# A change to a kernel

A Trainium2 kernel in raw Bass. Each change is traced through the code before it is run; then its result is given, and at the end why.

## The inputs

From the reference program:

~~~python
D_MODEL = 1024
BATCH = 1
SEQ = 256
DEPTH = 2
HEAD_DIM = 64
BRANCH_WIDTH = D_MODEL
N_BRANCH = 3
SSM_INNER = BRANCH_WIDTH
SSM_HEAD_DIM = 64
SSM_HEADS = SSM_INNER // SSM_HEAD_DIM
SSM_GROUPS = 4
SSM_HEADS_PER_GROUP = SSM_HEADS // SSM_GROUPS
SSM_STATE = 128
SSM_CONV_DIM = SSM_INNER + 2 * SSM_GROUPS * SSM_STATE
CONV_WIDTH = 4
SSD_CHUNK = 128
SWA_HEADS = BRANCH_WIDTH // HEAD_DIM
SWA_KV_HEADS = 4
SWA_GROUP = SWA_HEADS // SWA_KV_HEADS
SWA_WINDOW = 128
SWA_BLOCK = 128
FOX_HEADS = BRANCH_WIDTH // HEAD_DIM
FOX_BLOCK = 128
ROPE_THETA = 10000.0
NORM_EPS = 1e-6
IN_SIZES = (SSM_CONV_DIM, SSM_INNER, SSM_HEADS,
            SWA_HEADS * HEAD_DIM, SWA_KV_HEADS * HEAD_DIM, SWA_KV_HEADS * HEAD_DIM, BRANCH_WIDTH,
            FOX_HEADS * HEAD_DIM, FOX_HEADS * HEAD_DIM, FOX_HEADS * HEAD_DIM, FOX_HEADS, BRANCH_WIDTH,
            N_BRANCH * D_MODEL)
N_IN = sum(IN_SIZES)
DEPTH_2 = 1
MEM_LEN = 256
SSM_WIDTH = 512
SSM_GROUP = 16
SSM_STATE_2 = 64
def setup_inputs(seed=0):
    out = dict(first_inputs(seed))
    for name, value in second_inputs(seed + 1).items():
        if name != "x":
            out[name + "_2"] = value
    return out
def setup_inputs(seed=0):
    import zlib
    import numpy as np
    out = dict(_drawn_inputs(seed))
    spreads = {}
    factors = {'sinks': 3.731,
     'g_mem_2': 8.0,
     'lam_re_2': 64.0,
     'log_dt_2': 173.504,
     'c_im_2': 28.816,
     'g_q_2': 26.126,
     'g_k_2': 35.378,
     'g_qm_2': 6.594,
     'g_km_2': 7.961,
     'b_group_2': 52.976,
     'b_expert_2': 36.951,
     'lam_im_2': 8.0,
     'b_re_2': 8.0,
     'b_im_2': 8.0,
     'c_re_2': 8.0,
     'w_glu_2': 4.385,
     'g_ffn_2': 6.909}
    for name, (base, spread) in spreads.items():
        noise = np.random.default_rng([zlib.crc32(name.encode()), seed]).standard_normal(out[name].shape)
        drawn = base * np.exp(spread * noise) if base else spread * noise
        out[name] = __import__('jax').numpy.asarray(drawn.astype(out[name].dtype))
    for name, factor in factors.items():
        out[name] = (out[name] * factor).astype(out[name].dtype)
    return out
~~~

## The kernel

This version passes the check below. Parts that the changes do not touch are left out, as marked.

~~~python
from contextlib import ExitStack
from dataclasses import dataclass
import numpy as np
import concourse.bass as bass
from concourse import mybir
F32 = mybir.dt.float32
F32R = mybir.dt.float32r
BF16 = mybir.dt.bfloat16
I32 = mybir.dt.int32
ALU = mybir.AluOpType
ACT = mybir.ActivationFunctionType
AX = mybir.AxisListType.X
ADD, SUB, MUL, MAX, MIN = ALU.add, ALU.subtract, ALU.mult, ALU.max, ALU.min
P = 128
D = 1024
S = 256
T = S // P
KD = D // P
# ... lines 19 to 23 left out
LAYERS = 2
AHEAD = 3
PK = 2
CH = 512
EPS = 1e-6
NEG = -1e30
XBC, ZA, DT, KV, ZB = 0, 2048, 3072, 4112, 4624
NARROW = 32
QB, CQ, CK, CV, CF, CZ, GATES = 3088, 5648, 6672, 7696, 8720, 8736, 9760
N_IN = GATES + 3 * D
HEADS, HD = 16, 64
# ... lines 35 to 42 left out
EXP, FF = 32, 512
NGRP, EPG = 4, 8
MORE = 3
# ... lines 46 to 49 left out
RING, LOOK = 8, 6
SKIP = 1048576.0
MAMBA = [2, 2, 2, 2, 1] * 2 + [1, 3, 1, 1, 1] + [1] * 9 + [1]
# ... lines 53 to 58 stand in the diff
UNITS, UNITS_DSA, UNITS_MEM = ([(t, h) for t in range(T) for h in range(0, n, 2)] for n in (HEADS, 8, 4))
def weave(main, side, n_main, shares):
    total, due, given = sum(shares), 0, 1
    next(main)
    for share in shares:
        next(side)
        due += share
        while given < n_main and given * total < due * n_main:
            next(main)
            given += 1
    for _ in main:
        pass
def run(steps):
    for _ in steps:
        pass
def braid(main, **sides):
    for side, pieces in BRAID:
        next(sides[side])
        for _ in range(pieces):
            next(main)
    for _ in main:
        pass
def idle(n):
    for _ in range(n):
        yield
def bc(ap, n):
    return ap.unsqueeze(2).to_broadcast([ap.shape[0], ap.shape[1], n])
# ... lines 86 to 88 left out
    def __call__(self, sem, by=1):
# ... lines 90 to 93 left out
        self.engine, self.sem, self.n = engine, sem, {}
        self.last = None
    def did(self, inst, sem=None, value=None):
        sem = self.sem if sem is None else sem
        if value is None:
            value = self.n.get(sem.name, 0) + 1
        self.n[sem.name] = value
        inst.then_inc(sem, 1)
        self.last = (sem, value)
    def prev(self):
        sem, value = self.last
        self.engine.wait_ge(sem, value)
class Banks:
    def __init__(self, slots):
        self.slots, self.at = slots, 0
# ... lines 109 to 112 left out
class Split:
# ... lines 114 to 118 left out
    heads: object = None
    col0: object = None
# ... lines 121 to 126 stand in the diff
    lhs: tuple
    src: object
# ... lines 129 to 135 left out
    split: object = None
    needs: object = None
# ... lines 138 to 143 stand in the diff
        starts = {}
        def sb(name, cols, dt=F32):
            starts[name] = -(-nc.sbuf_base // 32) * 32
            return ctx.enter_context(nc.sbuf_tensor(name, [P, cols], dt))
        def over_tile(name, cols, tile, skip=0, dt=F32R):
            return nc.alloc_sbuf_tensor_at(name, [P, cols], dt, offset=starts[tile] + 4 * skip)
# ... lines 150 to 162 stand in the diff
            sem(n) for n in ("squares_summed", "rs_guess", "tanh_made", "half_made", "gates_hi_made", "cum_made", "exp_abs", "a_made", "sink_exp", "ya_squared", "exp_soft",
# ... lines 164 to 166 left out
        masks_made, gates_lo, normed_made, split_made, conv_ready, adt_ready, xds_ready, lhs_ready, m_ready = (
            sem(n) for n in ("masks_made", "gates_lo_made", "normed_made", "split_made", "conv_ready", "adt_ready", "xds_ready", "lhs_ready", "m_ready"))
# ... lines 169 to 177 left out
        consts = sb("consts", 1280)
        small_cols = sb("small_cols", d["cols"].shape[1])
        x_t = sb("x", T * D)
        h_hi, h_lo = sb("h_hi", KD * S, F32R), sb("h_lo", KD * S, F32R)
        y_hi, y_lo = sb("y_hi", KD * S, F32R), sb("y_lo", KD * S, F32R)
        merged = sb("merged", T * D)
        R = [sb(f"r{i}", T * D) for i in range(11)]
# ... lines 185 to 191 stand in the diff
        idbf = sb("ident_bf16", P, BF16)
        maskbf = sb("masks_bf16", 3 * P, BF16)
# ... lines 194 to 196 left out
        bank_all = ctx.enter_context(nc.psum_tensor("bank", [P, 8 * CH], F32))
        banks = [bank_all[:, i * CH:(i + 1) * CH] for i in range(8)]
        ident, upto, ones_gt = consts[:, 0:128], consts[:, 128:256], consts[:, 256:512]
# ... lines 200 to 202 left out
        def tok(ap):
            return ap.rearrange("p (t c) -> p t c", t=T)
        def by_k(ap, k):
            return ap.rearrange("p (k s) -> p k s", k=k)
        cosT, sinT = tok(consts[:, 896:960]), tok(consts[:, 960:1024])
        x3, m3 = tok(x_t[:, :]), tok(merged[:, :])
        hT = tuple(by_k(a[:, :], KD) for a in (h_hi, h_lo))
# ... lines 210 to 212 left out
        spare = [over_tile(f"spare{i}", T * D, f"w_hi{i}", 0, F32) for i in range(4)] + [over_tile(f"spare_{n}", T * D, n, 0, F32) for n in ("h_lo", "y_lo")]
        at = [0]
# ... lines 215 to 224 stand in the diff
        narrow = tok(stat(T * NARROW))
# ... lines 226 to 230 left out
        ang, sn2, cs2, tmp2, n2 = (stat(64) for _ in range(5))
# ... lines 232 to 237 stand in the diff
        red_g, red_e = stat(T), stat(T * NGRP)
# ... lines 239 to 248 left out
        def split(tag, src, pair, n_k, ready=None, heads=None, col0=None, whole=False):
            scaled_splits[0] += col0 is not None and not whole
            return Split(tag, src, pair, n_k, ready, heads, col0, scaled_splits[0], whole)
        def cols_of(tag, w, c0, n, dst3, dcol, kind="plain", scale=None, lhs=hT, whole=False):
            got = []
            for o in range(0, n, CH):
                m = min(CH, n - o)
                got.append(Chunk((tag, o // CH), lhs, w[:, c0 + o:c0 + o + m], KD, m, kind,
                                 dst=lambda t, o=o, m=m: dst3[:, t, dcol + o:dcol + o + m], scale=scale, whole=whole))
            return got
        def mix_of(tag, y3, n_k, wg, wp, bias, first, lhs=None, **ready):
# ... lines 260 to 270 left out
        def out_of(tag, w, ready, whole=False, scale=None):
# ... lines 272 to 276 left out
        xbc = [tok(R[0][:, :]), tok(R[1][:, :])]
        za, kvb, qb, zb = tok(R[2][:, :]), tok(R[7][:, 0:D]), tok(R[6][:, :]), tok(R[8][:, :])
        cq, ck, cv, zc = (tok(R[i][:, :]) for i in range(4))
        y_a, y_b, y_c = (tok(R[i][:, :]) for i in (5, 8, 3))
        normed = tok(R[9][:, :])
# ... lines 282 to 295 left out
        cum = over_tile("cum", S, "r10", D)[:, :]
        mem3, memT = tok(R[7][:, :]), by_k(R[5][:, :], KD)
# ... lines 298 to 311 stand in the diff
            e["window"] = (cols_of(("cq", l), w, CQ, D, cq, 0, scale=HD ** -0.5)
# ... lines 313 to 320 left out
        kmv = tok(R[4][:, :])
        u3 = tok(R[5][:, 0:D])
        qk = tok(R[6][:, :])
# ... lines 324 to 340 left out
            tile = R[{"mem": 7, "ssm": 5}[tag]]
# ... lines 342 to 366 left out
        def n_pieces(chunks):
            return sum(c.n_k // c.pk for c in chunks)
# ... lines 369 to 391 left out
        ht = [tok(over_tile(f"ht_{n}", T * D, f"r{2 + i}")[:, :]) for i, n in enumerate(("hi", "lo"))]
        xt = [tuple(by_k(over_tile(f"xt_{n}{i}", KD * 2 * P, f"r{4 + 2 * i + j}")[:, :], KD) for j, n in enumerate(("hi", "lo"))) for i in range(2)]
# ... lines 394 to 423 left out
        def tensor_program(e):
# ... lines 425 to 434 left out
                return b, banks[b]
# ... lines 436 to 443 stand in the diff
                    done.then_inc(full[b], 1)
            def blocks_of(y3, n_k):
                return [y3[:, t, k * P:(k + 1) * P] for t in range(T) for k in range(n_k)]
            def do_split(s):
                if s.heads is not None:
                    await_drained(("pv", s.heads) + last_pv[s.heads])
# ... lines 450 to 455 stand in the diff
                else:
                    e.wait_ge(split_made, 4 * s.order)
# ... lines 458 to 476 left out
            def dense(chunks):
                for c in chunks:
# ... lines 479 to 511 left out
                    got = [take(bulk, (c.name, t)) for t in range(T)]
                    if c.bias is not None:
# ... lines 514 to 523 stand in the diff
                            for k in range(PK):
# ... lines 525 to 534 left out
            def attention(tag, units, heads, dv, keys_of, products, rest, v_of, p_buf, pT_buf):
                per_bank = min(CH // dv, heads)
                filled = {}
                for i in range(len(units) + 2):
                    if i < len(units):
# ... lines 540 to 548 stand in the diff
                        t, h0 = units[i - 1]
# ... lines 550 to 578 left out
            def mamba(l):
# ... lines 580 to 614 left out
                for n in range(len(todo) + 1):
# ... lines 616 to 633 left out
                        done.then_inc(full[b], 1)
# ... lines 635 to 640 stand in the diff
                yield
                transposes(("kT", l), blocks_of(k_flat, KVH))
                yield
                await_drained(("kT", l, 1))
# ... lines 645 to 653 stand in the diff
            def forget(l):
# ... lines 655 to 668 left out
                await_drained(("cum", l))
# ... lines 670 to 679 stand in the diff
                yield
                e.wait_ge(normed_made, nx(normed_made, T))
                transposes(("memT",), blocks_of(normed, KD))
# ... lines 683 to 688 stand in the diff
                await_split(s)
            def sparse():
# ... lines 691 to 704 left out
# ... lines 705 to 713 stand in the diff
# ... lines 714 to 717 left out
# ... lines 718 to 724 stand in the diff
# ... lines 725 to 763 left out
            def moe():
# ... lines 765 to 806 left out
                for x in range(BLOCKS + 1):
                    for i in range(units_in(x)):
# ... lines 809 to 838 left out
                        if x == 0 and i == 7:
# ... lines 840 to 855 stand in the diff
            run(dense(e2["kmv"]))
# ... lines 857 to 872 left out
        def vector_program(v):
# ... lines 874 to 876 left out
            def await_full(key):
                b, n = acc[key]
                v.wait_ge(full[b], n)
                return b, n, banks[b]
            def await_drained(key):
                b, n = acc[key]
                v.wait_ge(drained[b], n)
            def tt(out_, a, b, op, sem=None, value=None):
                o.did(v.tensor_tensor(out_, a, b, op), sem, value)
            def ts(out_, a, s1, s2, op0, op1=None, sem=None, value=None):
                o.did(v.tensor_scalar(out_, a, s1, s2, op0) if op1 is None else v.tensor_scalar(out_, a, s1, s2, op0, op1), sem, value)
            def stt(out_, a, s1, b, op0, op1, sem=None, value=None):
                o.did(v.scalar_tensor_tensor(out_, a, s1, b, op0, op1), sem, value)
# ... lines 890 to 901 left out
            def rms_factor():
                parts, ss, r, tmp = nrm
                v.wait_ge(squares_summed, nx(squares_summed))
                o.did(v.tensor_reduce(ss, parts.rearrange("p (t h) -> p t h", h=2), AX, ADD))
                o.prev()
                rsqrt(r, ss, 1.0 / D, tmp)
                return r
            def normalize(src3, dst3):
# ... lines 910 to 915 stand in the diff
                if s.whole:
                    for g, (dst,), k in groups if s.col0 is not None else ():
                        b, n, bank = await_full(("split", s.tag, g))
# ... lines 919 to 937 left out
            def evict(c):
                for t in range(T if c.out != "turned" else 0):
                    if c.out == "silu":
                        e_t = scratch[n_silu[0] % 2]
                        n_silu[0] += 1
                        v.wait_ge(tanh_made, nx(tanh_made))
# ... lines 944 to 950 stand in the diff
# ... lines 951 to 975 left out
            def feed(upto):
                while n_fed[0] <= min(upto, n_halved - 1):
                    n = n_fed[0]
                    n_fed[0] += 1
                    v.wait_ge(w_hi, n + 1)
                    tt(halves(n)[1], raw_of(n), halves(n)[0].bitcast(F32), SUB, w_lo)
            def dense(chunks):
                for c in chunks:
                    if c.split is not None:
                        do_split(c.split)
                    for k0 in range(0, c.n_k, c.pk):
                        feed(n_piece[0] + AHEAD)
                        n_piece[0] += 1
                        if k0 + c.pk == c.n_k:
                            evict(c)
                        yield
# ... lines 992 to 1556 left out
            def moe():
# ... lines 1558 to 1601 left out
                for t in range(T):
                    v.wait_ge(in_y[t], 16)
                    yt = R[2 + t][:, :].rearrange("p (c d) -> p c d", c=2)
# ... lines 1605 to 1628 stand in the diff
            v.wait_ge(in_final, 16)
# ... lines 1630 to 1645 left out
        def scalar_program(a):
# ... lines 1647 to 1653 stand in the diff
                a.wait_ge(full[b], n)
                return b, banks[b]
            def await_drained(key):
                b, n = acc[key]
                a.wait_ge(drained[b], n)
            def feed(upto):
                while n_fed[0] <= min(upto, n_halved - 1):
                    n = n_fed[0]
                    n_fed[0] += 1
                    a.wait_ge(in_raw[n % 6], 16 * (n // 6 + 1))
                    if n >= 4:
                        a.wait_ge(*used_at[n - 4])
                    a.copy(halves(n)[0], raw_of(n)).then_inc(w_hi, 1)
            def rsqrt(r, x):
                a.wait_ge(var_made, nx(var_made))
# ... lines 1669 to 1682 stand in the diff
                    for g, (dst,), k in groups_of(s) if s.col0 is None else ():
                        b, bank = await_full(("split", s.tag, g))
# ... lines 1685 to 1696 left out
            def evict(c):
                if c.out == "turned":
# ... lines 1699 to 1701 left out
                    a.copy(c.dst, bank[0:c.n, 0:S]).then_inc(drained[b], 1)
                    return
# ... lines 1704 to 1718 stand in the diff
                        a.activation(c.dst(t), bank[:, :], ACT.Tanh, scale=0.5).then_inc(drained[b], 1)
                    elif c.out == "gate":
                        if gate_free[t] is not None:
                            a.wait_ge(*gate_free[t])
# ... lines 1723 to 1729 stand in the diff
# ... lines 1730 to 1737 left out
            def dense(chunks):
                for c in chunks:
                    if c.split is not None:
                        do_split(c.split)
                    for k0 in range(0, c.n_k, c.pk):
                        feed(n_piece[0] + AHEAD)
                        n_piece[0] += 1
                        if k0 + c.pk == c.n_k:
                            evict(c)
                        yield
# ... lines 1748 to 1756 left out
            def exp_of_abs(r):
                a.wait_ge(abs_made, nx(abs_made))
                a.activation(r, r, ACT.Exp, scale=-1.0).then_inc(exp_abs, 1)
            def mamba(l):
                for half in range(2):
# ... lines 1762 to 1768 stand in the diff
# ... lines 1769 to 1799 left out
            def attention(tag, units, heads, dv, keys_of, p_buf, pT_buf, stats_of, sink=False):
# ... lines 1801 to 1803 left out
                for i in range(len(units) + 2):
# ... lines 1805 to 1816 left out
                    if i >= 2 and sink:
                        t, h0 = units[i - 2]
                        for j in range(2):
                            g = (t, (h0 + j) // per_bank)
                            filled[g] = filled.get(g, 0) + 1
                            if filled[g] == per_bank:
                                c = t * heads + g[1] * per_bank
                                a.wait_ge(sink_sum, nx(sink_sum))
                                a.activation(es_b[:, c:c + per_bank], es_b[:, c:c + per_bank], ACT.Exp).then_inc(sink_exp, 1)
                    yield
# ... lines 1827 to 1832 stand in the diff
# ... lines 1833 to 1908 left out
            def moe():
# ... lines 1910 to 1919 left out
                for x in range(BLOCKS + 1):
                    for i in range(units_in(x)):
# ... lines 1922 to 1941 left out
                        if x < BLOCKS and i == 5:
                            b, n = acc[("gate", x)]
                            a.wait_ge(m_used, first_unit(x) + 4)
                            a.activation(by_k(hid[x % 2], 4), apart(banks[b][:, :], 4), ACT.Silu).then_inc(drained[b], 1)
                b, n = acc[("down", BLOCKS - 1, 0)]
# ... lines 1947 to 1968 stand in the diff
            rms_factor(x3, normed2)
# ... lines 1970 to 1982 left out
        def pool_program(g):
# ... lines 1984 to 1993 stand in the diff
                        if c.bias is not None:
# ... lines 1995 to 2035 left out
        def sync_program(s):
            n_piece, n_fed = [0], [0]
            def feed(upto):
                while n_fed[0] <= min(upto, len(pieces) - 1):
                    n = n_fed[0]
                    n_fed[0] += 1
                    if n >= 6 + n_halved:
                        s.wait_ge(*used_at[n - 6])
                    elif n >= 6:
                        s.wait_ge(w_lo, n - 5)
                    s.dma_start(raw_of(n), pieces[n][0]).then_inc(in_raw[n % 6], 16)
            def dense(chunks):
                for c in chunks:
                    for k0 in range(0, c.n_k, c.pk):
                        feed(n_piece[0] + AHEAD + 2)
                        n_piece[0] += 1
                        yield
# ... lines 2053 to 2075 left out
            def ssm():
                yield
                for u in range(8):
# ... lines 2079 to 2089 left out
                        s.dma_start(R[0][:, :].rearrange("p (k n) -> p k n", k=4), d["w_glu"].rearrange("(k p) n -> p k n", p=P)).then_inc(in_glu, 16)
# ... lines 2091 to 2100 stand in the diff
                    for m in range(LAYERS):
                        s.dma_start(gates_raw[:, m * G:(m + 1) * G], d["rows"][:, ROWS1[m] + 80:ROWS1[m] + 80 + 3 * D].rearrange("a (p g) -> p (a g)", p=P)).then_inc(in_gates, 16)
# ... lines 2103 to 2168 left out
    pos = np.arange(S, dtype=np.float32)
    inv = (np.float32(10000.0) ** (-np.arange(0, HD, 2, dtype=np.float32) / np.float32(HD))).astype(np.float32)
# ... lines 2171 to 2182 left out
def kernel(**inputs):
# ... lines 2184 to 2188 left out
    cols, at = [], []
# ... lines 2190 to 2201 left out
    rows, rat = [], []
# ... lines 2203 to 2229 left out
    thin = np.concatenate([a["w_in"][:, :, c:c + 16] for c in (DT, CF)], 2)
# ... lines 2231 to 2235 left out
    feed, d = {}, {}
    for n, v in arrays.items():
        v = np.ascontiguousarray(v)
# ... lines 2239 to 2245 stand in the diff
    r = run(nc, [feed], core_ids=[0])
    return r.results[0]["out_x"].reshape(1, S, D)
~~~

## The check

Each version is built for the chip and then run in the instruction-level simulator with its race detector on. The run must end, and the outputs must be finite and agree with the reference within bounds. A version can fail by a data race, a semaphore race, a deadlock, NaN or inf, wrong values, a read of memory that it has not written, or a refusal by the build. The simulator fills memory that was never written with NaN and refuses most reads of bytes that still belong to an earlier tile.

## Change 1, to the kernel above

~~~diff
--- before.py
+++ after.py
@@ -53,6 +53,7 @@
 WINDOW = [3, 1, 3, 1, 1, 1] + [1] * 18 + [1]
 FORGET = [1, 1] + [1] * 18 + [1]
 PREPARE = [1, 4, 3] + [1, 1, 1, 1, 1, 1, 2, 2] * 2 + [1]
+FIRST, NEXT = [2, 3, 4], [23, 1]
 BRAID = [("S", 4), ("S", 2), ("S", 2), ("C", 4), ("S", 2), ("C", 0), ("C", 3), ("S", 3), ("C", 3), ("S", 2), ("C", 0), ("C", 1), ("C", 0),
          ("S", 2), ("C", 0), ("C", 1), ("M", 2), ("C", 0), ("C", 1), ("S", 2), ("C", 0), ("C", 1), ("C", 0), ("M", 1), ("S", 1),
          ("M", 1), ("M", 1), ("M", 0), ("M", 1), ("S", 0), ("M", 0), ("M", 0), ("S", 0)]
@@ -121,6 +122,7 @@
     order: int = 0
     whole: bool = False
     scale: object = None
+    halved: bool = False
 @dataclass
 class Chunk:
     name: tuple
@@ -138,6 +140,7 @@
     whole: bool = False
     pk: int = PK
     gate: object = None
+    halved: object = None
 def build(nc, d, out):
     ctx = ExitStack()
     with ctx:
@@ -150,13 +153,15 @@
         def sem(name):
             return ctx.enter_context(nc.semaphore(name))
         own_act, own_dve, own_pool = sem("act"), sem("dve"), sem("pool")
-        in_consts, in_x, in_rows, in_mem, in_pos = (sem("in_" + n) for n in ("consts", "x", "rows", "mem", "pos"))
+        in_ident, in_consts, in_cols, in_rows, in_mem, in_pos = (sem("in_" + n) for n in ("ident", "consts", "cols", "rows", "mem", "pos"))
+        in_x = [sem(f"in_x{i}") for i in range(2)]
         in_rows2, in_final, in_glu, in_router, stored = (sem(n) for n in ("in_rows2", "in_final", "in_glu", "in_router", "stored"))
         in_raw = [sem(f"in_raw{i}") for i in range(6)]
         in_bias = [sem(f"in_bias{i}") for i in range(2)]
         in_gates, gates_stored = sem("in_gate_bias"), sem("gate_bias_stored")
         in_b, in_c = ([sem(f"in_{n}{i}") for i in range(2)] for n in ("b_quarter", "c_quarter"))
         w_hi, w_lo, w_used, bias_used = sem("w_hi_made"), sem("w_lo_made"), sem("w_used"), sem("bias_used")
+        factor_made, inverse_ready = sem("factor_made"), sem("inverse_ready")
         full = [sem(f"full{i}") for i in range(8)]
         drained = [sem(f"drained{i}") for i in range(8)]
         squares_summed, rs_guess, tanh_made, half_made, gates_hi, cum_made, exp_abs, a_made, sink_exp, ya_squared, exp_soft, trig_made, dt5_made, rad_made, gelu_tanh, glu_tanh, gate_silu = (
@@ -185,7 +190,7 @@
         w_raw = sb("w_raw", 6 * PK * CH)
         w_halves = [(sb(f"w_hi{i}", PK * CH, F32R), sb(f"w_lo{i}", PK * CH, F32R)) for i in range(4)]
         bias_rows = [sb(f"bias{i}", CH) for i in range(2)]
-        small = sb("small", 1856)
+        small = sb("small", 1888)
         picks = sb("picks", 17, F32R)
         rows = sb("rows", 80)
         scratch = [sb(f"scratch{i}", CH) for i in range(4)]
@@ -215,10 +220,15 @@
         def stat(n):
             a = small[:, at[0]:at[0] + n]
             at[0] += n
-            if at[0] > 1856:
+            if at[0] > 1888:
                 raise ValueError("statistics area is full")
             return a
         nrm = (stat(2 * T), stat(T), stat(T), stat(T))
+        row_r, row_q, row_h, row_inv = (stat(T) for _ in range(4))
+        at[0] += -at[0] % 8
+        inv_at = at[0]
+        inv3 = stat(3 * T)
+        inv_halves = over_tile("inv_halves", 3 * T, "small", inv_at)[:, :]
         dt, adt, z_a, q_a, z_f, q_f = (tok(stat(32)) for _ in range(6))
         lf2 = tok(stat(T * 64))
         lf = lf2[:, :, 0:16]
@@ -232,6 +242,8 @@
         sn3, cs3 = tok(sn2), tok(cs2)
         dt5, rad, th, thn, tht, c5, s5, nr, ni, fr5, fi5, den = (stat(ST) for _ in range(12))
         wc, ws = [c5] + [stat(ST) for _ in range(7)], [s5] + [stat(ST) for _ in range(7)]
+        at[0] += -at[0] % 8
+        inverse = over_tile("inverse", S, "small", at[0])[0:3, :]
         head_stats, mem_stats = ([stat(T * n) for _ in range(3)] for n in (9, 8))
         wi_all, top8 = stat(4 * T), stat(8 * T)
         lg, le = stat(T * NGRP), stat(T * EXP)
@@ -298,14 +310,17 @@
         G = 3 * D // P
         gates_raw = merged[:, 0:LAYERS * G]
         gates_half = [over_tile(f"gates_{n}", LAYERS * G, "merged", (i + 1) * P)[:, :] for i, n in enumerate(("hi", "lo"))]
-        bias_halves = [over_tile(f"bias_halves{i}", CH, f"bias{i}")[0:2, :] for i in range(2)]
+        bias_halves = [over_tile(f"bias_halves{i}", CH, f"bias{i}")[0:3, :] for i in range(2)]
         L = []
         for l in range(LAYERS):
             w, wp, gb, g0, c = d["w_in"][l], d["w_proj"][l], d["gate_rows"], l * 3 * D, COLS1[l]
             e = {}
-            e["h"] = split(("h", l), normed, hT, KD, col0=c["norm"])
+            e["h"] = split(("h", l), x3, hT, KD, col0=c["norm"])
+            e["h"].halved = True
             thin = Chunk(("narrow", l), hT, d["w_narrow"][l], KD, NARROW, "turned", dst=scratch[0][0:NARROW, 0:S], pk=KD)
-            e["first"] = [thin] + cols_of(("xbc0", l), w, XBC, D, xbc[0], 0)
+            xbc0 = cols_of(("xbc0", l), w, XBC, D, xbc[0], 0)
+            xbc0[0].halved = e["h"]
+            e["first"] = [xbc0[0], thin, xbc0[1]]
             e["mamba"] = (cols_of(("xbc1", l), w, XBC + D, D, xbc[1], 0) + cols_of(("za", l), w, ZA, D, za, 0, "silu")
                           + cols_of(("qb", l), w, QB, D, qb, 0, scale=HD ** -0.5) + cols_of(("kv", l), w, KV, CH, kvb, 0)
                           + cols_of(("zb", l), w, ZB, D, zb, 0, "silu"))
@@ -436,8 +451,8 @@
             def await_drained(key):
                 b, n = acc[key]
                 e.wait_ge(drained[b], n)
-            def transposes(key, blocks, width=4):
-                for g, b0 in enumerate(range(0, len(blocks), width)):
+            def transposes(key, blocks, width=4, first=0):
+                for g, b0 in enumerate(range(0, len(blocks), width), first):
                     b, bank = take(work, key + (g,))
                     for j, blk in enumerate(blocks[b0:b0 + width]):
                         done = e.transpose(bank[0:blk.shape[1], j * P:(j + 1) * P], blk, ident)
@@ -450,6 +465,8 @@
                 if s.ready is not None:
                     e.wait_ge(*s.ready)
                 transposes(("split", s.tag), blocks_of(s.src, s.n_k), min(4, s.n_k))
+            def split_half(s, half):
+                transposes(("split", s.tag), [s.src[:, t, k * P:(k + 1) * P] for t in range(T) for k in range(4 * half, 4 * half + 4)], 4, 2 * half)
             def await_split(s):
                 if s.col0 is None or s.whole:
                     await_drained(("split", s.tag, T * s.n_k // min(4, s.n_k) - 1))
@@ -514,10 +531,12 @@
                         slot = n_bias[0] % 2
                         n_bias[0] += 1
                         e.wait_ge(in_bias[slot], 16 * ((n_bias[0] + 1) // 2))
-                        for b, bank in got:
-                            done = e.matmul(bank[:, 0:c.n], picks[0:2, 16:17].to_broadcast([2, P]), bias_halves[slot][:, 0:c.n], start=True, stop=False)
+                        for t, (b, bank) in enumerate(got):
+                            done = e.matmul(bank[:, 0:c.n], inverse[:, t * P:(t + 1) * P], bias_halves[slot][:, 0:c.n], start=True, stop=False)
                         done.then_inc(bias_used, 1)
                     for k0 in range(0, c.n_k, c.pk):
+                        if c.halved is not None and k0 in (0, 4):
+                            e.wait_ge(split_made, 4 * c.halved.order - 2 + k0 // 2)
                         n, hi, lo = next_piece()
                         ends = k0 + PK == c.n_k
                         for t, (b, bank) in enumerate(got):
@@ -540,9 +559,9 @@
                         t, h0 = units[i]
                         keys = keys_of(t)
                         got = [take(score_banks, ("sc", tag, i, j)) for j in range(2)]
-                        last = [products(h0 + j, t, got[j][1][:, 0:keys], rest is None) for j in range(2)]
-                        if rest is not None:
-                            last = [rest(h0 + j, t, got[j][1][:, 0:keys]) for j in range(2)]
+                        last = [products(h0 + j, t, got[j][1][:, 0:keys], not rest) for j in range(2)]
+                        for added in rest:
+                            last = [added(h0 + j, t, got[j][1][:, 0:keys]) for j in range(2)]
                         for j in range(2):
                             last[j].then_inc(full[got[j][0]], 1)
                     if 1 <= i <= len(units):
@@ -635,6 +654,8 @@
                     yield
                 yield
             def window(l):
+                e.wait_ge(inverse_ready, l + 1)
+                transposes(("inv", l), [inv3[:, 3 * t:3 * t + 3] for t in range(T)])
                 yield from idle(4)
                 e.wait_ge(rope_ready, 2 * (l + 1))
                 transposes(("qT", l), blocks_of(q_rot, KD))
@@ -645,9 +666,9 @@
                 def products(h, t, dst, alone):
                     keys, par = (t + 1) * P, HD * (h % 2)
                     return e.matmul(dst, qT[par:par + HD, h // 2, t * P:(t + 1) * P], kT_b[par:par + HD, h // KVH, 0:keys], start=True, stop=alone)
-                def rest(h, t, dst):
+                def masks(h, t, dst):
                     return e.matmul(dst, idbf[:, :], causal_mask if t == 0 else window_mask, start=False, stop=True)
-                yield from attention(("b", l), UNITS, HEADS, HD, lambda t: (t + 1) * P, products, rest,
+                yield from attention(("b", l), UNITS, HEADS, HD, lambda t: (t + 1) * P, products, (masks,),
                                      lambda h, b: kvb[:, b, 256 + (h // 4) * HD:256 + (h // 4 + 1) * HD],
                                      [R[4][:, 0:CH], R[4][:, CH:2 * CH]], [R[4][:, 2 * CH:3 * CH], R[4][:, 3 * CH:4 * CH]])
                 yield
@@ -670,10 +691,11 @@
                 def products(h, t, dst, alone):
                     keys, par = (t + 1) * P, HD * (h % 2)
                     return e.matmul(dst, qT[par:par + HD, h // 2, t * P:(t + 1) * P], kT_c[par:par + HD, h // 2, 0:keys], start=True, stop=alone)
-                def rest(h, t, dst):
-                    e.matmul(dst, picks[:, h:h + 1].to_broadcast([P, P]), cum[:, 0:(t + 1) * P], start=False, stop=False)
+                def sums(h, t, dst):
+                    return e.matmul(dst, picks[:, h:h + 1].to_broadcast([P, P]), cum[:, 0:(t + 1) * P], start=False, stop=False)
+                def masks(h, t, dst):
                     return e.matmul(dst[:, t * P:(t + 1) * P], idbf[:, :], causal_mask, start=False, stop=True)
-                yield from attention(("c", l), UNITS, HEADS, HD, lambda t: (t + 1) * P, products, rest, lambda h, b: cv[:, b, h * HD:(h + 1) * HD],
+                yield from attention(("c", l), UNITS, HEADS, HD, lambda t: (t + 1) * P, products, (sums, masks), lambda h, b: cv[:, b, h * HD:(h + 1) * HD],
                                      [R[4][:, 0:CH], R[4][:, CH:2 * CH]], [R[4][:, 2 * CH:3 * CH], R[4][:, 3 * CH:4 * CH]])
                 yield
             def prepare():
@@ -683,6 +705,26 @@
                 yield
                 for _ in PREPARE[2:]:
                     yield
+            def first(l):
+                if l == 0:
+                    e.wait_ge(in_ident, 16)
+                    e.wait_ge(in_x[0], 16 * T)
+                    split_half(L[l]["h"], 0)
+                yield
+                if l == 0:
+                    e.wait_ge(in_x[1], 16 * T)
+                else:
+                    for t in range(T):
+                        await_drained(((("out", l - 1), 1), t))
+                split_half(L[l]["h"], 1)
+                yield
+                yield
+            def next_norm(l):
+                yield
+                for t in range(T):
+                    await_drained(((("out", l - 1), 0), t))
+                split_half(L[l]["h"], 0)
+                yield
             def norm_split(s):
                 e.wait_ge(normed_made, nx(normed_made, T))
                 do_split(s)
@@ -705,9 +747,9 @@
                 def products(h, t, dst, alone):
                     par = 64 * (h % 2)
                     return e.matmul(dst, aT[par:par + 64, h // 2, t * P:(t + 1) * P], aT[par:par + 64, 4, :], start=True, stop=alone)
-                def rest(h, t, dst):
+                def masks(h, t, dst):
                     return e.matmul(dst, idbf[:, :], selmask[:, t * S:(t + 1) * S], start=False, stop=True)
-                yield from attention("dsa", UNITS_DSA, 8, HD, lambda t: S, products, rest, lambda h, b: qk[:, b, 576:640],
+                yield from attention("dsa", UNITS_DSA, 8, HD, lambda t: S, products, (masks,), lambda h, b: qk[:, b, 576:640],
                                      [R[9][:, 0:CH], R[9][:, CH:2 * CH]], [R[9][:, 2 * CH:3 * CH], R[9][:, 3 * CH:4 * CH]])
             def memory():
                 yield
@@ -718,7 +760,7 @@
                 await_drained(("kTm", 1))
                 def products(h, t, dst, alone):
                     return e.matmul(dst, qT_m[:, h, t * P:(t + 1) * P], kT_m[:, h, :], start=True, stop=alone)
-                yield from attention("mem", UNITS_MEM, 4, 128, lambda t: S, products, None, lambda h, b: kmv[:, b, CH + h * 128:CH + (h + 1) * 128],
+                yield from attention("mem", UNITS_MEM, 4, 128, lambda t: S, products, (), lambda h, b: kmv[:, b, CH + h * 128:CH + (h + 1) * 128],
                                      [R[9][:, 0:CH], R[9][:, CH:2 * CH]], [R[9][:, 2 * CH:3 * CH], R[9][:, 3 * CH:4 * CH]])
             def ssm():
                 await_drained((("u2", 0), 1))
@@ -840,16 +882,15 @@
                             rows_of(0)
                         if x % 2 and i == 11 and q < PAIRS:
                             rows_of(q)
-            e.wait_ge(in_consts, 32)
             for l in range(LAYERS):
-                norm_split(L[l]["h"])
-                run(dense(L[l]["first"]))
+                weave(dense(L[l]["first"]), first(l), n_pieces(L[l]["first"]), FIRST)
+                e.wait_ge(in_consts, 16)
                 e.wait_ge(masks_made, 1)
                 weave(dense(L[l]["mamba"]), mamba(l), n_pieces(L[l]["mamba"]), MAMBA)
                 weave(dense(L[l]["window"]), window(l), n_pieces(L[l]["window"]), WINDOW)
                 weave(dense(L[l]["forget"]), forget(l), n_pieces(L[l]["forget"]), FORGET)
                 if l < LAYERS - 1:
-                    run(dense(L[l]["last"]))
+                    weave(dense(L[l]["last"]), next_norm(l + 1), n_pieces(L[l]["last"]), NEXT)
                 else:
                     weave(dense(L[l]["last"]), prepare(), n_pieces(L[l]["last"]), PREPARE)
             await_drained(("memT", 3))
@@ -910,6 +951,30 @@
                 r = rms_factor()
                 for t in range(T):
                     ts(dst3[:, t, :], src3[:, t, :], r[:, t:t + 1], None, MUL, sem=normed_made)
+            def split_half(s, half):
+                for j in range(T):
+                    g = 2 * half + j
+                    b, n, bank = await_full(("split", s.tag, g))
+                    if half:
+                        v.wait_ge(split_made, 4 * s.order - 5 + g)
+                    tt(by_k(scratch[2 + j][:, :], 4), by_k(bank[:, :], 4), bc(small_cols[:, s.col0 + 4 * half:s.col0 + 4 * half + 4], P), MUL, drained[b], n)
+                for j in range(T):
+                    hi, lo = (a[:, 4 * half:4 * half + 4, j * P:(j + 1) * P] for a in s.pair)
+                    v.wait_ge(half_made, nx(half_made))
+                    tt(lo, by_k(scratch[2 + j][:, :], 4), hi.bitcast(F32), SUB, split_made)
+            def row_factor():
+                r = rms_factor()
+                ts(row_r, r, 1.0, None, MUL)
+                ts(row_q, r, HD ** -0.5, None, MUL)
+                ts(row_h, r, 0.5, None, MUL, sem=factor_made)
+                tt(row_inv, r, nrm[1], MUL)
+                o.prev()
+                by_part = [a.rearrange("p (t i) -> p t i", i=3) for a in (inv_halves, inv3)]
+                high = [by_part[0][:, :, i] for i in (0, 2)]
+                for dst in high:
+                    o.did(v.tensor_copy(dst, row_inv))
+                o.prev()
+                tt(by_part[1][:, :, 1], row_inv, by_part[1][:, :, 0], SUB, inverse_ready)
             def do_split(s):
                 groups = list(groups_of(s))
                 w = width_of(s)
@@ -944,7 +1009,8 @@
                         ts(e_t[:, 0:c.n], e_t[:, 0:c.n], 0.5, 0.5, MUL, ADD)
                         o.prev()
                         b, n, bank = await_full((c.name, t))
-                        tt(c.dst(t), bank[:, 0:c.n], e_t[:, 0:c.n], MUL, drained[b], n)
+                        v.wait_ge(factor_made, c.name[0][1] + 1)
+                        stt(c.dst(t), bank[:, 0:c.n], row_r[:, t:t + 1], e_t[:, 0:c.n], MUL, MUL, drained[b], n)
                     elif c.out == "gate" and c.whole:
                         pass
                     elif c.out == "branch" and c.whole:
@@ -1605,24 +1671,35 @@
                     stt(x3[:, t, :], yt[:, 0, :], top1[:, t:t + 1], x3[:, t, :], MUL, ADD)
                     o.prev()
                     stt(x3[:, t, :], yt[:, 1, :], top2[:, t:t + 1], x3[:, t, :], MUL, ADD, x_final)
-            v.wait_ge(in_consts, 32)
-            o.did(v.tensor_copy(maskbf[:, 0:3 * P], consts[:, 512:896]))
-            o.did(v.tensor_copy(picks[:, :], consts[:, 1250:1267]))
-            o.did(v.memset(lf2, 0.0))
-            o.did(v.tensor_copy(idbf[:, :], ident), masks_made)
-            v.wait_ge(in_x, 32)
-            for l in range(LAYERS):
-                normalize(x3, normed)
-                do_split(L[l]["h"])
+            def first(l):
                 if l == 0:
+                    v.wait_ge(in_cols, 16)
+                    split_half(L[l]["h"], 0)
+                yield
+                split_half(L[l]["h"], 1)
+                row_factor()
+                yield
+                if l == 0:
+                    v.wait_ge(in_ident, 16)
+                    v.wait_ge(in_consts, 16)
+                    o.did(v.tensor_copy(maskbf[:, 0:3 * P], consts[:, 512:896]))
+                    o.did(v.tensor_copy(picks[:, :], consts[:, 1250:1267]))
+                    o.did(v.memset(lf2, 0.0))
+                    o.did(v.tensor_copy(idbf[:, :], ident), masks_made)
                     v.wait_ge(gates_hi, 1)
                     tt(gates_half[1], gates_raw, gates_half[0].bitcast(F32), SUB, gates_lo)
-                run(dense(L[l]["first"]))
+                yield
+            def next_norm(l):
+                yield
+                split_half(L[l]["h"], 0)
+                yield
+            for l in range(LAYERS):
+                weave(dense(L[l]["first"]), first(l), n_pieces(L[l]["first"]), FIRST)
                 weave(dense(L[l]["mamba"]), mamba(l), n_pieces(L[l]["mamba"]), MAMBA)
                 weave(dense(L[l]["window"]), window(l), n_pieces(L[l]["window"]), WINDOW)
                 weave(dense(L[l]["forget"]), forget(l), n_pieces(L[l]["forget"]), FORGET)
                 if l < LAYERS - 1:
-                    run(dense(L[l]["last"]))
+                    weave(dense(L[l]["last"]), next_norm(l + 1), n_pieces(L[l]["last"]), NEXT)
                 else:
                     weave(dense(L[l]["last"]), prepare(), n_pieces(L[l]["last"]), PREPARE)
             r = rms_factor()
@@ -1647,7 +1724,7 @@
             nx = Awaited()
             o = Own(a, own_act)
             n_piece, n_fed, n_merged = [0], [0], [0]
-            n_normed = T * (LAYERS + 2)
+            n_normed = T * 2
             silus, gate_free = [], [None, None]
             def await_full(key):
                 b, n = acc[key]
@@ -1669,14 +1746,23 @@
                 o.did(a.activation(r, x, ACT.Ln))
                 o.prev()
                 a.activation(r, r, ACT.Exp, scale=-0.5).then_inc(rs_guess, 1)
+            def squares(src3, junk3, h):
+                parts = nrm[0]
+                for t in range(T):
+                    done = a.activation(junk3[:, t, h * CH:(h + 1) * CH], src3[:, t, h * CH:(h + 1) * CH], ACT.Square,
+                                        accum_out=parts[:, 2 * t + h:2 * t + h + 1])
+                return done
+            def root():
+                parts, ss, r, tmp = nrm
+                rsqrt(r, ss)
             def rms_factor(src3, junk3):
-                parts, ss, r, tmp = nrm
-                for t in range(T):
-                    for h in range(2):
-                        done = a.activation(junk3[:, t, h * CH:(h + 1) * CH], src3[:, t, h * CH:(h + 1) * CH], ACT.Square,
-                                            accum_out=parts[:, 2 * t + h:2 * t + h + 1])
-                done.then_inc(squares_summed, 1)
-                rsqrt(r, ss)
+                squares(src3, junk3, 0)
+                squares(src3, junk3, 1).then_inc(squares_summed, 1)
+                root()
+            def split_half(s, half):
+                for j in range(T):
+                    await_drained(("split", s.tag, 2 * half + j))
+                    a.copy(s.pair[0][:, 4 * half:4 * half + 4, j * P:(j + 1) * P], by_k(scratch[2 + j][:, :], 4)).then_inc(half_made, 1)
             def do_split(s):
                 w = width_of(s)
                 if s.whole:
@@ -1704,15 +1790,16 @@
                 for t in range(T):
                     if c.out == "plain":
                         b, bank = await_full((c.name, t))
-                        if c.scale is None:
+                        if c.whole:
                             a.copy(c.dst(t), bank[:, 0:c.n]).then_inc(drained[b], 1)
                         else:
-                            a.mul(c.dst(t), bank[:, 0:c.n], c.scale).then_inc(drained[b], 1)
+                            by = row_r if c.scale is None else row_q
+                            a.mul(c.dst(t), bank[:, 0:c.n], by[:, t:t + 1]).then_inc(drained[b], 1)
                     elif c.out == "silu":
                         if len(silus) >= 2:
                             await_drained(silus[-2])
                         b, bank = await_full((c.name, t))
-                        a.activation(scratch[len(silus) % 2][:, 0:c.n], bank[:, 0:c.n], ACT.Tanh, scale=0.5).then_inc(tanh_made, 1)
+                        a.activation(scratch[len(silus) % 2][:, 0:c.n], bank[:, 0:c.n], ACT.Tanh, scale=row_h[:, t:t + 1]).then_inc(tanh_made, 1)
                         silus.append((c.name, t))
                     elif c.out == "gate" and c.whole:
                         b, bank = await_full((c.name, t))
@@ -1723,7 +1810,7 @@
                         if t == 0 and c.split is not None and c.split.col0 is not None and not c.split.whole:
                             a.wait_ge(split_made, 4 * c.split.order)
                         b, bank = await_full((c.name, t))
-                        a.activation(scratch[2 + t][:, :], bank[:, :], ACT.Tanh, scale=0.5).then_inc(drained[b], 1)
+                        a.activation(scratch[2 + t][:, :], bank[:, :], ACT.Tanh, scale=row_h[:, t:t + 1]).then_inc(drained[b], 1)
                         mix_first = c.name[0] in (("ya", 0), ("ya", 1))
                         if mix_first:
                             gate_free[t] = None
@@ -1762,7 +1849,9 @@
                     copy_blocks(("raw", l, half), raw_c[half], KD)
                     if half == 0:
                         b, bank = await_full(("thin", l))
-                        a.copy(narrow, tok(bank[:, 0:T * NARROW])).then_inc(drained[b], 1)
+                        for t in range(T):
+                            done = a.mul(narrow[:, t, :], bank[:, t * NARROW:(t + 1) * NARROW], row_r[:, t:t + 1])
+                        done.then_inc(drained[b], 1)
                     yield from idle(4)
                     a.wait_ge(conv_made, nx(conv_made))
                     a.activation(R[3 + half][:, :], R[half][:, :], ACT.Tanh, scale=0.5).then_inc(tanh_made, 1)
@@ -1827,6 +1916,8 @@
             p_4, pT_4 = [R[4][:, 0:CH], R[4][:, CH:2 * CH]], [R[4][:, 2 * CH:3 * CH], R[4][:, 3 * CH:4 * CH]]
             p_9, pT_9 = [R[9][:, 0:CH], R[9][:, CH:2 * CH]], [R[9][:, 2 * CH:3 * CH], R[9][:, 3 * CH:4 * CH]]
             def window(l):
+                b, bank = await_full(("inv", l, 0))
+                a.copy(inverse, bank[0:3, 0:S]).then_inc(drained[b], 1)
                 yield from idle(4)
                 copy_blocks(("qT", l), qT, KD)
                 exp_of_abs(lf)
@@ -1947,22 +2038,40 @@
                 a.wait_ge(m_used, N_UNITS)
                 a.wait_ge(scattered[(BLOCKS - 1) % 2], 16 * ((BLOCKS - 1) // 2))
                 a.copy(y_out[(BLOCKS - 1) % 2][:, 0:CH], banks[b][:, :]).then_inc(drained[b], 1)
-            a.wait_ge(in_consts, 32)
-            a.wait_ge(in_x, 32)
-            for l in range(LAYERS):
-                if l:
-                    await_drained(((("out", l - 1), 1), 1))
-                rms_factor(x3, normed)
-                do_split(L[l]["h"])
+            def first(l):
+                if l == 0:
+                    split_half(L[l]["h"], 0)
+                    a.wait_ge(in_x[0], 16 * T)
+                yield
+                split_half(L[l]["h"], 1)
+                if l == 0:
+                    squares(x3, normed, 0)
+                    a.wait_ge(in_x[1], 16 * T)
+                else:
+                    for t in range(T):
+                        await_drained(((("out", l - 1), 1), t))
+                squares(x3, normed, 1).then_inc(squares_summed, 1)
+                root()
+                a.wait_ge(factor_made, l + 1)
+                yield
                 if l == 0:
                     a.wait_ge(in_gates, 16 * LAYERS)
                     a.copy(gates_half[0], gates_raw).then_inc(gates_hi, 1)
-                run(dense(L[l]["first"]))
+                yield
+            def next_norm(l):
+                yield
+                split_half(L[l]["h"], 0)
+                for t in range(T):
+                    await_drained(((("out", l - 1), 0), t))
+                squares(x3, normed, 0)
+                yield
+            for l in range(LAYERS):
+                weave(dense(L[l]["first"]), first(l), n_pieces(L[l]["first"]), FIRST)
                 weave(dense(L[l]["mamba"]), mamba(l), n_pieces(L[l]["mamba"]), MAMBA)
                 weave(dense(L[l]["window"]), window(l), n_pieces(L[l]["window"]), WINDOW)
                 weave(dense(L[l]["forget"]), forget(l), n_pieces(L[l]["forget"]), FORGET)
                 if l < LAYERS - 1:
-                    run(dense(L[l]["last"]))
+                    weave(dense(L[l]["last"]), next_norm(l + 1), n_pieces(L[l]["last"]), NEXT)
                 else:
                     weave(dense(L[l]["last"]), prepare(), n_pieces(L[l]["last"]), PREPARE)
             await_drained(((("out", LAYERS - 1), 1), 1))
@@ -1984,10 +2093,10 @@
             o = Own(g, own_pool)
             def gate_biases():
                 g.wait_ge(gates_lo, 1)
-                for i in range(2):
+                for i, half in enumerate((0, 0, 1)):
                     for m in range(LAYERS):
-                        g.dma_start(d["gate_rows"][i:i + 1, m * 3 * D:(m + 1) * 3 * D].rearrange("a (p g) -> p (a g)", p=P), gates_half[i][:, m * G:(m + 1) * G]).then_inc(gates_stored, 16)
-                g.wait_ge(gates_stored, 32 * LAYERS)
+                        g.dma_start(d["gate_rows"][i:i + 1, m * 3 * D:(m + 1) * 3 * D].rearrange("a (p g) -> p (a g)", p=P), gates_half[half][:, m * G:(m + 1) * G]).then_inc(gates_stored, 16)
+                g.wait_ge(gates_stored, 48 * LAYERS)
                 n = 0
                 for l in range(LAYERS):
                     for c in L[l]["forget"] + L[l]["last"]:
@@ -2091,10 +2200,16 @@
                     yield
                 yield
                 yield
-            s.dma_start(consts[:, 0:1280], d["consts"]).then_inc(in_consts, 16)
-            s.dma_start(small_cols[:, :], d["cols"]).then_inc(in_consts, 16)
-            for t in range(T):
-                s.dma_start(x_t[:, t * D:(t + 1) * D], d["x"][t * P:(t + 1) * P, :]).then_inc(in_x, 16)
+            def load_x(half):
+                for t in range(T):
+                    s.dma_start(x3[:, t, half * CH:(half + 1) * CH], d["x"][t * P:(t + 1) * P, half * CH:(half + 1) * CH]).then_inc(in_x[half], 16)
+            load_x(0)
+            s.dma_start(ident, d["consts"][:, 0:P]).then_inc(in_ident, 16)
+            feed(0)
+            s.dma_start(small_cols[:, :], d["cols"]).then_inc(in_cols, 16)
+            load_x(1)
+            feed(2)
+            s.dma_start(consts[:, P:1280], d["consts"][:, P:1280]).then_inc(in_consts, 16)
             for l in range(LAYERS):
                 load_rows(l)
                 if l == 0:
@@ -2239,7 +2354,7 @@
         feed["in_" + n] = v
         d[n] = nc.dram_tensor("in_" + n, v.shape, mybir.dt.from_np(v.dtype), kind="ExternalInput").ap()
     d["cols_at"], d["rows_at"] = at, rat
-    d["gate_rows"] = nc.dram_tensor("gate_rows", (2, LAYERS * 3 * D), F32R, kind="Internal").ap()
+    d["gate_rows"] = nc.dram_tensor("gate_rows", (3, LAYERS * 3 * D), F32R, kind="Internal").ap()
     d["y_rows"] = nc.dram_tensor("y_rows", (2 * S, D), F32, kind="Internal").ap()
     out = nc.dram_tensor("out_x", (S, D), F32, kind="ExternalOutput").ap()
     build(nc, d, out)
~~~

### Trace

1. The hunks in order.
 - Schedule constants: `FIRST, NEXT = [2, 3, 4], [23, 1]`.
 - Fields `Split.halved` and `Chunk.halved`.
 - Semaphores: `in_ident`, `in_cols`, two `in_x`, `factor_made`, `inverse_ready`.
 - `small` grows from 1856 to 1888 columns and gains `row_r/q/h/inv`, `inv3`, and overlays `inv_halves` and `inverse`.
 - `bias_halves` gets three rows; the h split now reads `x3`; `e["first"]` becomes `[xbc0[0], thin, xbc0[1]]`.
 - PE: `transposes(first=)`, `split_half`, a bias matmul with `inverse`, a `split_made` wait in `dense`, `rest` as a tuple, `first`, `next_norm`, and a weave in place of `norm_split` plus `run(dense)`.
 - DVE: `split_half`, `row_factor`, a scaled silu, `first`, `next_norm`.
 - ACT: the same split, scaled evictions, the copy to `inverse`, `n_normed`.
 - Pool stores three bias rows. Sync loads x in halves. `gate_rows` becomes (3, ...).

2. Space in `small`. The new columns are 4·2 = 8 and 3·2 = 6, plus two paddings of at most 7: at most 28, against 32 added. The `stat` guard holds. `inverse` takes 256 columns from `at[0]` without advancing it, so later statistics share those columns. The printed ones (`head_stats`, `mem_stats`, `wi_all`, `top8`, `lg`, `le`, `red_g`, `red_e`) belong to the second block. Statistics in the left-out lines cannot be checked.

3. Arithmetic of the bias. Is the product complete? `inv_halves` gets the rounded value in columns 0 and 2, and `inv3` column 1 gets the remainder, so the rows are hi, lo, hi. Pool stores halves `(0, 0, 1)`, so the bias rows are hi, hi, lo. The sum is hi·hi + lo·hi + hi·lo, which is right. `row_inv` is `r * nrm[1]`. It equals 1/r only if `rsqrt` leaves the scaled variance in `ss`. ACT's `rsqrt(r, ss)` takes `ACT.Ln` of `ss` itself after `var_made`, which fits that. The pool wait `48 * LAYERS` is three rows × LAYERS × 16, which agrees.

4. `inverse` on PE. The bias matmul has no direct wait on ACT's copy. In `window(l)` ACT copies `inverse` before its `qT` copies, and PE's attention needs those later drains. Biased chunks stand in `forget` and `last`, as pool's loop over `L[l]["forget"] + L[l]["last"]` shows. The copy is therefore earlier in ACT's strict FIFO than work PE has already waited for. The key `("inv", l, 0)` matches `key + (g,)` with g = 0.

5. Counts of `split_made`. For order o the count before the split is 4o−4. Half 0 adds two, reaching 4o−2; half 1 adds two, reaching 4o. PE waits `4 * order - 2 + k0 // 2`: 4o−2 at k0 = 0 and 4o at k0 = 4. DVE's half 1 waits 4o−5+g: 4o−3 for g = 2 and 4o−2 for g = 3, which protects `scratch[2]` and `scratch[3]`. `half_made` gets one increment per `j` and one `nx` per `j`. The counts agree.

6. Who supplies those increments for layer 0, and does PE issue its part before waiting? PE runs `weave(dense(L[0]["first"]), first(0), n, FIRST)`. In `weave` the first act is `next(main)`; only then does `for share in shares: next(side)` begin. `n_pieces` is 4 + 1 + 4 = 9, and `given` starts at 1.
 - `next(main)` enters `dense` at `xbc0[0]`, which has `halved = e["h"]`, `n_k` 8 and `pk` 2. With k0 = 0 PE issues `e.wait_ge(split_made, 4 * 1 - 2 + 0)`, taking order 1 for the first scaled split created. That is a wait for 2.
 - Only afterwards does `next(side)` issue `split_half(L[0]["h"], 0)`, the transposes whose results are to be split.

7. Can `split_made` reach 2 without those transposes? DVE's `split_half` begins `await_full(("split", s.tag, g))`, and that `full` is incremented by the last transpose of the group (`done.then_inc(full[b], 1)` in `transposes`). ACT's copy waits for DVE's drain, and DVE's `lo` waits for `half_made`. So PE waits on `split_made`, which needs DVE, which needs `full`, which needs a later instruction in PE's own stream. The skill page on TensorE lets only LDWEIGHTS be pulled forward past MATMULs, which start in program order. A transpose is a matmul, so it does not pass the wait.

8. Could `dense` on PE yield before its first piece, so that `next(main)` stops short of the wait? Inside the piece loop the new lines follow directly on `for k0 in range(0, c.n_k, c.pk):`, and `next_piece()` comes right after, so there is no yield there. Lines 479 to 511, at the head of a chunk, are left out; a yield there would alter this.
 - The printed `dense` of DVE, ACT and sync each yield once at the end of a piece, and `weave` counts the first `next(main)` as one piece given.
 - The shares also match that form. After side step 1 `given` goes to 2 (k0 = 0 and 2 done), then half 1 is split, then piece 3 with k0 = 4 follows.
 - Under that reading piece 1 precedes half 0 at layer 0. At layer 1 half 0 has already been split in `next_norm(1)`, so the same order is sound there.

9. Do ACT and DVE stall by themselves? Their first `next(main)` calls `feed(0 + AHEAD)`, pieces 0 to 3, with no `used_at` wait for n < 4. They then reach `split_half`: DVE at `full`, ACT at `drained`. Both stand behind PE, which closes the cycle.

10. `next_norm(1)`. If the last stage has 24 pieces, the side runs after 23, when chunk `(("out", 0), 0)` is complete, and its drain is keyed `((("out", 0), 0), t)`. The new h overwrites `hT`, and PE's transposes follow its earlier matmuls on `hT`. Whether `out_of` reads `hT` stands in left-out lines 272 to 276.

11. Evictions. ACT waits `factor_made` in the second side step, after `given` = 2; the first scaled eviction is at piece 4. `row_r[:, t:t + 1]` is a [P, 1] scale, legal on ScalarE. DVE's silu waits on `factor_made` itself. `narrow` is scaled per t on ACT. Layer 1 rewrites `row_r` only after `squares_summed`, which ACT issues behind its layer 0 evictions. This is sound.

12. Loads. `in_x[half]` gets 32 and is waited at `16 * T` = 32. `in_ident` covers columns 0 to 127, `in_consts` the rest. DVE waits both before copying the masks, and `in_cols` before `small_cols`.

13. Weighing. The arithmetic, counts and loads hold. The first fault met is PE's wait for `split_made` at 2 ahead of the transposes that cause it, on every schedule, unless a left-out chunk-head yield in PE's `dense` intervenes. The forecast is a kernel that stops in layer 0's first stage.

Verdict before the run: it deadlocks (chance of passing: 30 in 100).

### Result

The version deadlocked.

~~~text
DeadlockException: Deadlock detected!
simulate(): machine quiescent with 12 timeline(s) still parked — deadlock:
  Core 0: DVE waits for PE, PE waits for DVE.
  Core 0: DVE is stuck at I-10757 (TensorTensor, kernel.py:926): full4 (Sem140) is 0 and must be >= 1. PE I-98 (Matmult, kernel.py:458) would add 1, but comes 17 instructions after I-80, where PE is stuck; 171 more instructions would add to it.
  Core 0: PE is stuck at I-80 (EventSemaphore, just before kernel.py:477): split_made (Sem183) is 0 and must be >= 2. DVE I-10761 (TensorTensor, kernel.py:926) would add 1, but comes 2 instructions after I-10757, where DVE is stuck; 15 more instructions would add to it.
  Core 0: PL is stuck at I-19195 (DMACopy, kernel.py:2098): gates_lo_made (Sem181) is 0 and must be >= 1. DVE I-10819 (TensorTensor, kernel.py:926) would add 1, but comes 36 instructions after I-10
~~~

## Why change 1 failed

Another version passed the same check. Against the failing version (the hunks that bear on the fault; 3 others are left out):

~~~diff
--- before.py
+++ after.py
@@ -53,14 +53,15 @@
 WINDOW = [3, 1, 3, 1, 1, 1] + [1] * 18 + [1]
 FORGET = [1, 1] + [1] * 18 + [1]
 PREPARE = [1, 4, 3] + [1, 1, 1, 1, 1, 1, 2, 2] * 2 + [1]
-FIRST, NEXT = [2, 3, 4], [23, 1]
+FIRST, NEXT = [1, 4, 4], [22, 2]
 BRAID = [("S", 4), ("S", 2), ("S", 2), ("C", 4), ("S", 2), ("C", 0), ("C", 3), ("S", 3), ("C", 3), ("S", 2), ("C", 0), ("C", 1), ("C", 0),
          ("S", 2), ("C", 0), ("C", 1), ("M", 2), ("C", 0), ("C", 1), ("S", 2), ("C", 0), ("C", 1), ("C", 0), ("M", 1), ("S", 1),
          ("M", 1), ("M", 1), ("M", 0), ("M", 1), ("S", 0), ("M", 0), ("M", 0), ("S", 0)]
 UNITS, UNITS_DSA, UNITS_MEM = ([(t, h) for t in range(T) for h in range(0, n, 2)] for n in (HEADS, 8, 4))
-def weave(main, side, n_main, shares):
-    total, due, given = sum(shares), 0, 1
-    next(main)
+def weave(main, side, n_main, shares, head=1):
+    total, due, given = sum(shares), 0, head
+    for _ in range(head):
+        next(main)
     for share in shares:
         next(side)
         due += share
@@ -883,7 +884,7 @@
                         if x % 2 and i == 11 and q < PAIRS:
                             rows_of(q)
             for l in range(LAYERS):
-                weave(dense(L[l]["first"]), first(l), n_pieces(L[l]["first"]), FIRST)
+                weave(dense(L[l]["first"]), first(l), n_pieces(L[l]["first"]), FIRST, 0)
                 e.wait_ge(in_consts, 16)
                 e.wait_ge(masks_made, 1)
                 weave(dense(L[l]["mamba"]), mamba(l), n_pieces(L[l]["mamba"]), MAMBA)
@@ -1694,7 +1694,7 @@
                 split_half(L[l]["h"], 0)
                 yield
             for l in range(LAYERS):
-                weave(dense(L[l]["first"]), first(l), n_pieces(L[l]["first"]), FIRST)
+                weave(dense(L[l]["first"]), first(l), n_pieces(L[l]["first"]), FIRST, 0)
                 weave(dense(L[l]["mamba"]), mamba(l), n_pieces(L[l]["mamba"]), MAMBA)
                 weave(dense(L[l]["window"]), window(l), n_pieces(L[l]["window"]), WINDOW)
                 weave(dense(L[l]["forget"]), forget(l), n_pieces(L[l]["forget"]), FORGET)
@@ -2066,7 +2066,7 @@
                 squares(x3, normed, 0)
                 yield
             for l in range(LAYERS):
-                weave(dense(L[l]["first"]), first(l), n_pieces(L[l]["first"]), FIRST)
+                weave(dense(L[l]["first"]), first(l), n_pieces(L[l]["first"]), FIRST, 0)
                 weave(dense(L[l]["mamba"]), mamba(l), n_pieces(L[l]["mamba"]), MAMBA)
                 weave(dense(L[l]["window"]), window(l), n_pieces(L[l]["window"]), WINDOW)
                 weave(dense(L[l]["forget"]), forget(l), n_pieces(L[l]["forget"]), FORGET)
~~~

`weave` begins with `next(main)` before its first `next(side)`. On PE, main is `dense(L[0]["first"])`; its first chunk carries `halved`, so at k0 = 0 it issues `e.wait_ge(split_made, 4 * c.halved.order - 2 + k0 // 2)`, a wait for 2. The transposes of `split_half(L[0]["h"], 0)` stand in `first(0)`, later in PE's stream. DVE adds to `split_made` only after `await_full`, and that `full` comes from those transposes.

The message shows the ring: PE at I-80 needs `split_made` ≥ 2 (I-10761 would add 1); DVE at I-10757 needs full4 ≥ 1, which PE I-98 would add, 17 instructions after I-80. The rule is program order, read from the code and the message. The kernel before the change was safe: `norm_split(L[l]["h"])` ran ahead of `run(dense(...))`. At layer 1, half 0 is split earlier, in `next_norm`.

The repair's `head` argument, 0 for FIRST with `[1, 4, 4]`, runs the first side step before any piece. It is a cure. DVE and ACT get the same head; whether PE's alone would suffice is not run.

A chip would hang too: the TensorE page lets only LDWEIGHTS be pulled ahead, so a transpose cannot pass the wait.

The trace in hindsight. Step 6 decided it: PE waits for `split_made` at 2 before it issues `split_half(L[0]["h"], 0)`, and I-80's "must be >= 2" confirms order 1. Recounted: 4 + 1 + 4 = 9 pieces; the split counts 4o−2 and 4o; 14 new columns plus at most 14 of padding make 28 against 32. Step 8 left open a yield at the head of a chunk in PE's `dense`, among left-out lines; the message settles that none saved it. Step 9 is confirmed for DVE, stuck at full4; the printed part of the message does not show ACT. Steps 2 and 10 rest in part on left-out lines (other statistics, `out_of`), and this run settles neither.

To carry over. When a straight prologue becomes a side generator woven into a main one, write out each engine's first instructions in the order the weave calls them, and check that no wait precedes, in the same stream, the instruction that leads to its increment.
